# HGRN2 recurrence levels: half-size diagonal blocks for the small levels, and the top level's evacuation moved to the scalar engine

A Trainium2 kernel in raw Bass, reviewed for correctness before it was run.

## The reference

~~~python
import jax, jax.numpy as jnp
from jax import lax
import numpy as np
D_MODEL = 2048
BATCH = 1
SEQ = 256
DEPTH = 1
RMS_EPS = 1e-6
ROPE_THETA = 10000.0
MIX_WIDTH = D_MODEL
HG_WIDTH = MIX_WIDTH // 2
HG_DK = 128
HG_DV = 128
HG_HEADS = HG_WIDTH // HG_DV
HG_CHUNK = 64
NSA_WIDTH = MIX_WIDTH - HG_WIDTH
NSA_DH = 64
NSA_HEADS = NSA_WIDTH // NSA_DH
NSA_KV = 2
NSA_REP = NSA_HEADS // NSA_KV
CMP_LEN = 32
CMP_STRIDE = 16
CMP_HIDDEN = 256
SEL_LEN = 64
SEL_TOP = 16
WINDOW = 512
Q_BLOCK = 128
MEM_LEN = 256
X_HEADS = 4
X_DH = 128
D_FF = ((8 * D_MODEL // 3) + 255) // 256 * 256
IN_SIZES = (HG_HEADS * HG_DK, HG_HEADS * HG_DK, HG_WIDTH, HG_WIDTH,
            NSA_WIDTH,
            NSA_KV * NSA_DH, NSA_KV * NSA_DH,
            NSA_KV * NSA_DH, NSA_KV * NSA_DH,
            NSA_KV * NSA_DH, NSA_KV * NSA_DH,
            NSA_HEADS * 3)
D_IN = sum(IN_SIZES)
kernel_name = "hybrid_hgrn2_nsa_macaron_layer"
def rmsnorm(x, w):
    xf = x.astype(jnp.float32)
    y = xf * lax.rsqrt(jnp.mean(xf * xf, axis=-1, keepdims=True) + RMS_EPS)
    return (y * w.astype(jnp.float32)).astype(x.dtype)
def swiglu(h, w_gate, w_up, w_down):
    return (jax.nn.silu(h @ w_gate) * (h @ w_up)) @ w_down
def rope(t, positions):
    half = t.shape[-1] // 2
    inv = ROPE_THETA ** (-jnp.arange(half, dtype=jnp.float32) / half)
    ang = positions.astype(jnp.float32)[..., None] * inv
    cos, sin = jnp.cos(ang)[:, :, None, :], jnp.sin(ang)[:, :, None, :]
    tf = t.astype(jnp.float32)
    t1, t2 = tf[..., :half], tf[..., half:]
    return jnp.concatenate([t1 * cos - t2 * sin, t2 * cos + t1 * sin], axis=-1).astype(t.dtype)
def masked_softmax(s, mask):
    s = jnp.where(mask, s.astype(jnp.float32), -jnp.inf)
    m = jnp.max(s, axis=-1, keepdims=True)
    m = jnp.where(jnp.isfinite(m), m, 0.0)
    e = jnp.where(mask, jnp.exp(s - m), 0.0)
    return e / jnp.maximum(jnp.sum(e, axis=-1, keepdims=True), 1e-30)
def hgrn2_mix(q, f_logit, i, g, lb, norm_w):
    B, S = q.shape[:2]
    nc = S // HG_CHUNK
    lb = lb.reshape(HG_HEADS, HG_DK)
    f = lb + (1.0 - lb) * jax.nn.sigmoid(f_logit.astype(jnp.float32))
    logf = jnp.log(f)
    k = 1.0 - f
    def chunks(t, d):
        return t.astype(jnp.float32).reshape(B, nc, HG_CHUNK, HG_HEADS, d).transpose(1, 0, 3, 2, 4)
    causal = jnp.tril(jnp.ones((HG_CHUNK, HG_CHUNK), dtype=bool))[:, :, None]
    def step(state, inp):
        qc, kc, lfc, vc = inp
        b = jnp.cumsum(lfc, axis=2)
        o_inter = jnp.einsum('bhck,bhkv->bhcv', qc * jnp.exp(b), state)
        diff = b[:, :, :, None, :] - b[:, :, None, :, :]
        decay = jnp.exp(jnp.where(causal, diff, -jnp.inf))
        att = jnp.einsum('bhtk,bhsk,bhtsk->bhts', qc, kc, decay)
        o_intra = jnp.einsum('bhts,bhsv->bhtv', att, vc)
        b_last = b[:, :, -1:, :]
        new_state = jnp.exp(b_last[:, :, 0, :])[..., None] * state + \
            jnp.einsum('bhsk,bhsv->bhkv', kc * jnp.exp(b_last - b), vc)
        return new_state, o_inter + o_intra
    state0 = jnp.zeros((B, HG_HEADS, HG_DK, HG_DV), jnp.float32)
    _, o = lax.scan(step, state0, (chunks(q, HG_DK), chunks(k, HG_DK), chunks(logf, HG_DK), chunks(i, HG_DV)))
    o = o.transpose(1, 0, 3, 2, 4).reshape(B, S, HG_HEADS, HG_DV)
    o = o * lax.rsqrt(jnp.mean(o * o, axis=-1, keepdims=True) + RMS_EPS)
    o = o.reshape(B, S, HG_WIDTH) * norm_w.astype(jnp.float32) * jax.nn.silu(g.astype(jnp.float32))
    return o.astype(q.dtype)
def nsa_mix(q, kc_tok, vc_tok, ks, vs, kw, vw, gate_logits, pe, ck_w1, ck_w2, cv_w1, cv_w2):
    B, S = q.shape[:2]
    G, R, dh = NSA_KV, NSA_REP, NSA_DH
    scale = dh ** -0.5
    n_cmp = (S - CMP_LEN) // CMP_STRIDE + 1
    n_sel = S // SEL_LEN
    n_top = min(SEL_TOP, n_sel)
    n_qb = S // Q_BLOCK
    cidx = jnp.arange(n_cmp)[:, None] * CMP_STRIDE + jnp.arange(CMP_LEN)[None, :]
    def compress(tok, w1, w2):
        blocks = tok[:, cidx] + pe[None, None, :, None, :]
        blocks = blocks.transpose(0, 1, 3, 2, 4).reshape(B, n_cmp, G, CMP_LEN * dh)
        return (jax.nn.silu(blocks @ w1) @ w2).transpose(0, 2, 1, 3)
    kc = compress(kc_tok, ck_w1, ck_w2)
    vc = compress(vc_tok, cv_w1, cv_w2)
    c_start = jnp.arange(n_cmp) * CMP_STRIDE
    cmp_end = c_start + CMP_LEN - 1
    s_start = jnp.arange(n_sel) * SEL_LEN
    overlap = jnp.clip(jnp.minimum(c_start[:, None] + CMP_LEN, s_start[None, :] + SEL_LEN)
                       - jnp.maximum(c_start[:, None], s_start[None, :]), 0, None).astype(jnp.float32) / CMP_LEN
    to_bg = lambda t: t.transpose(0, 2, 1, 3)
    ksb = to_bg(ks).reshape(B, G, n_sel, SEL_LEN, dh)
    vsb = to_bg(vs).reshape(B, G, n_sel, SEL_LEN, dh)
    kw_pad = jnp.pad(to_bg(kw), ((0, 0), (0, 0), (WINDOW, 0), (0, 0)))
    vw_pad = jnp.pad(to_bg(vw), ((0, 0), (0, 0), (WINDOW, 0), (0, 0)))
    qg = q.reshape(B, S, G, R, dh).transpose(0, 2, 3, 1, 4)
    bidx = jnp.arange(B)[:, None, None, None]
    gidx = jnp.arange(G)[None, :, None, None]
    blk_ids = jnp.arange(n_sel)
    def block(qb_i):
        q0 = qb_i * Q_BLOCK
        qb = lax.dynamic_slice_in_dim(qg, q0, Q_BLOCK, axis=3)
        tpos = q0 + jnp.arange(Q_BLOCK)
        s_c = jnp.einsum('bgrqd,bgnd->bgrqn', qb, kc) * scale
        p_c = masked_softmax(s_c, cmp_end[None, :] <= tpos[:, None])
        o_c = jnp.einsum('bgrqn,bgnd->bgrqd', p_c.astype(vc.dtype), vc)
        imp = jnp.einsum('bgrqn,nj->bgqj', p_c, overlap)
        cur = tpos // SEL_LEN
        forced = (blk_ids[None, :] == 0) | (blk_ids[None, :] == cur[:, None]) | (blk_ids[None, :] == cur[:, None] - 1)
        future = blk_ids[None, :] > cur[:, None]
        score = jnp.where(forced, jnp.inf, jnp.where(future, -jnp.inf, imp))
        _, sel = lax.top_k(score, n_top)
        k_sel = ksb[bidx, gidx, sel]
        v_sel = vsb[bidx, gidx, sel].reshape(B, G, Q_BLOCK, n_top * SEL_LEN, dh)
        tok = sel[..., None] * SEL_LEN + jnp.arange(SEL_LEN)
        mask_s = (tok <= tpos[None, None, :, None, None]).reshape(B, G, 1, Q_BLOCK, n_top * SEL_LEN)
        s_s = jnp.einsum('bgrqd,bgqntd->bgrqnt', qb, k_sel).reshape(B, G, R, Q_BLOCK, n_top * SEL_LEN) * scale
        p_s = masked_softmax(s_s, mask_s)
        o_s = jnp.einsum('bgrqm,bgqmd->bgrqd', p_s.astype(v_sel.dtype), v_sel)
        kwb = lax.dynamic_slice_in_dim(kw_pad, q0, Q_BLOCK + WINDOW, axis=2)
        vwb = lax.dynamic_slice_in_dim(vw_pad, q0, Q_BLOCK + WINDOW, axis=2)
        kpos = q0 - WINDOW + jnp.arange(Q_BLOCK + WINDOW)
        dpos = tpos[:, None] - kpos[None, :]
        mask_w = (dpos >= 0) & (dpos < WINDOW) & (kpos[None, :] >= 0)
        s_w = jnp.einsum('bgrqd,bgkd->bgrqk', qb, kwb) * scale
        p_w = masked_softmax(s_w, mask_w)
        o_w = jnp.einsum('bgrqk,bgkd->bgrqd', p_w.astype(vwb.dtype), vwb)
        return jnp.stack([o_c, o_s, o_w], axis=0)
    outs = lax.map(block, jnp.arange(n_qb))
    outs = outs.transpose(1, 2, 0, 5, 3, 4, 6).reshape(3, B, S, NSA_HEADS, dh)
    gates = jax.nn.sigmoid(gate_logits.reshape(B, S, NSA_HEADS, 3)).transpose(3, 0, 1, 2)[..., None]
    o = jnp.sum(gates.astype(outs.dtype) * outs, axis=0)
    return o.reshape(B, S, NSA_WIDTH)
def mem_cross_attn(h, m, wq, wk, wv, wo):
    B, S, _ = h.shape
    M = m.shape[1]
    q = (h @ wq).reshape(B, S, X_HEADS, X_DH)
    k = (m @ wk).reshape(B, M, X_HEADS, X_DH)
    v = (m @ wv).reshape(B, M, X_HEADS, X_DH)
    s = jnp.einsum('bshd,bmhd->bhsm', q, k) * (X_DH ** -0.5)
    p = jax.nn.softmax(s.astype(jnp.float32), axis=-1).astype(v.dtype)
    o = jnp.einsum('bhsm,bmhd->bshd', p, v).reshape(B, S, X_HEADS * X_DH)
    return o @ wo
def setup_inputs(seed: int = 0) -> dict:
    key = jax.random.key(seed)
    k = jax.random.split(key, 30)
    f32 = jnp.float32
    L = DEPTH
    def w(kk, shape, fan_in):
        return jax.random.normal(kk, shape, f32) * fan_in ** -0.5
    def gain(kk, shape):
        return 1.0 + 0.01 * jax.random.normal(kk, shape, f32)
    x = jax.random.normal(k[0], (BATCH, SEQ, D_MODEL), f32)
    mem = jax.random.normal(k[1], (BATCH, MEM_LEN, D_MODEL), f32)
    positions = (jax.random.randint(k[2], (BATCH, 1), 0, 1024, dtype=jnp.int32)
                 + jnp.arange(SEQ, dtype=jnp.int32)[None, :]).astype(jnp.int32)
    return {
        'x': x, 'mem': mem, 'positions': positions,
        'ffn1_norm': gain(k[3], (L, D_MODEL)),
        'ffn1_w_gate': w(k[4], (L, D_MODEL, D_FF), D_MODEL),
        'ffn1_w_up': w(k[5], (L, D_MODEL, D_FF), D_MODEL),
        'ffn1_w_down': w(k[6], (L, D_FF, D_MODEL), D_FF),
        'mix_norm': gain(k[7], (L, D_MODEL)),
        'w_in': w(k[8], (L, D_MODEL, D_IN), D_MODEL),
        'hgrn_lb_logits': 0.5 * jax.random.normal(k[9], (L + 1, HG_HEADS * HG_DK), f32),
        'hgrn_out_norm': gain(k[10], (L, HG_WIDTH)),
        'nsa_cmp_pe': 0.1 * jax.random.normal(k[11], (L, CMP_LEN, NSA_DH), f32),
        'nsa_cmp_k_w1': w(k[12], (L, CMP_LEN * NSA_DH, CMP_HIDDEN), CMP_LEN * NSA_DH),
        'nsa_cmp_k_w2': w(k[13], (L, CMP_HIDDEN, NSA_DH), CMP_HIDDEN),
        'nsa_cmp_v_w1': w(k[14], (L, CMP_LEN * NSA_DH, CMP_HIDDEN), CMP_LEN * NSA_DH),
        'nsa_cmp_v_w2': w(k[15], (L, CMP_HIDDEN, NSA_DH), CMP_HIDDEN),
        'w_out': w(k[16], (L, MIX_WIDTH, D_MODEL), MIX_WIDTH),
        'xattn_norm': gain(k[17], (L, D_MODEL)),
        'mem_norm': gain(k[18], (L, D_MODEL)),
        'xattn_wq': w(k[19], (L, D_MODEL, X_HEADS * X_DH), D_MODEL),
        'xattn_wk': w(k[20], (L, D_MODEL, X_HEADS * X_DH), D_MODEL),
        'xattn_wv': w(k[21], (L, D_MODEL, X_HEADS * X_DH), D_MODEL),
        'xattn_wo': w(k[22], (L, X_HEADS * X_DH, D_MODEL), X_HEADS * X_DH),
        'ffn2_norm': gain(k[23], (L, D_MODEL)),
        'ffn2_w_gate': w(k[24], (L, D_MODEL, D_FF), D_MODEL),
        'ffn2_w_up': w(k[25], (L, D_MODEL, D_FF), D_MODEL),
        'ffn2_w_down': w(k[26], (L, D_FF, D_MODEL), D_FF),
        'final_norm': gain(k[27], (D_MODEL,)),
    }
def reference(x, mem, positions, ffn1_norm, ffn1_w_gate, ffn1_w_up, ffn1_w_down, mix_norm, w_in,
              hgrn_lb_logits, hgrn_out_norm, nsa_cmp_pe, nsa_cmp_k_w1, nsa_cmp_k_w2, nsa_cmp_v_w1,
              nsa_cmp_v_w2, w_out, xattn_norm, mem_norm, xattn_wq, xattn_wk, xattn_wv, xattn_wo,
              ffn2_norm, ffn2_w_gate, ffn2_w_up, ffn2_w_down, final_norm):
    B, S, _ = x.shape
    lb_all = jnp.cumsum(jax.nn.softmax(hgrn_lb_logits.astype(jnp.float32), axis=0), axis=0)
    split_at = [int(v) for v in np.cumsum(IN_SIZES)[:-1]]
    kv_heads = lambda t: t.reshape(B, S, NSA_KV, NSA_DH)
    for l in range(DEPTH):
        x = x + 0.5 * swiglu(rmsnorm(x, ffn1_norm[l]), ffn1_w_gate[l], ffn1_w_up[l], ffn1_w_down[l])
        h = rmsnorm(x, mix_norm[l])
        hq, hf, hi, hg, nq, nkc, nvc, nks, nvs, nkw, nvw, ngate = jnp.split(h @ w_in[l], split_at, axis=-1)
        o_hg = hgrn2_mix(hq.reshape(B, S, HG_HEADS, HG_DK), hf.reshape(B, S, HG_HEADS, HG_DK),
                         hi.reshape(B, S, HG_HEADS, HG_DV), hg, lb_all[l], hgrn_out_norm[l])
        o_nsa = nsa_mix(rope(nq.reshape(B, S, NSA_HEADS, NSA_DH), positions),
                        rope(kv_heads(nkc), positions), kv_heads(nvc),
                        rope(kv_heads(nks), positions), kv_heads(nvs),
                        rope(kv_heads(nkw), positions), kv_heads(nvw), ngate,
                        nsa_cmp_pe[l], nsa_cmp_k_w1[l], nsa_cmp_k_w2[l], nsa_cmp_v_w1[l], nsa_cmp_v_w2[l])
        x = x + jnp.concatenate([o_hg, o_nsa], axis=-1) @ w_out[l]
        x = x + mem_cross_attn(rmsnorm(x, xattn_norm[l]), rmsnorm(mem, mem_norm[l]),
                               xattn_wq[l], xattn_wk[l], xattn_wv[l], xattn_wo[l])
        x = x + 0.5 * swiglu(rmsnorm(x, ffn2_norm[l]), ffn2_w_gate[l], ffn2_w_up[l], ffn2_w_down[l])
    return rmsnorm(x, final_norm)
_drawn_inputs = setup_inputs
def setup_inputs(seed=0):
    import zlib
    import numpy as np
    out = dict(_drawn_inputs(seed))
    spreads = {}
    factors = {'ffn1_norm': 8.0,
     'mix_norm': 6.747,
     'hgrn_out_norm': 25.608,
     'nsa_cmp_pe': 10.021,
     'xattn_norm': 23.284,
     'mem_norm': 24.875,
     'ffn2_norm': 61.256,
     'final_norm': 31.838}
    for name, (base, spread) in spreads.items():
        noise = np.random.default_rng([zlib.crc32(name.encode()), seed]).standard_normal(out[name].shape)
        drawn = base * np.exp(spread * noise) if base else spread * noise
        out[name] = __import__('jax').numpy.asarray(drawn.astype(out[name].dtype))
    for name, factor in factors.items():
        out[name] = (out[name] * factor).astype(out[name].dtype)
    return out
~~~

## The kernel before

This version passed the check below.

Parts that the change does not touch are left out, as marked.

~~~python
from contextlib import ExitStack
import concourse.bass as bass
from concourse import mybir
P = 128
F32 = mybir.dt.float32
F32R = mybir.dt.float32r
I32 = mybir.dt.int32
U8 = mybir.dt.uint8
ALU = mybir.AluOpType
ACT = mybir.ActivationFunctionType
AX_X = mybir.AxisListType.X
D = 2048
SEQ = 256
NT = SEQ // P
MEM = 256
EPS = 1e-6
D_FF = 5632
HG_HEADS, HG_D = 8, 128
HG_W = HG_HEADS * HG_D
NSA_HEADS, NSA_KV, DH = 16, 2, 64
REP = NSA_HEADS // NSA_KV
CMP_LEN, CMP_STRIDE, CMP_HIDDEN = 32, 16, 256
N_CMP = (SEQ - CMP_LEN) // CMP_STRIDE + 1
CPAD = 16
X_HEADS, X_DH = 4, 128
D_IN = 4 * HG_W + NSA_HEADS * DH + 6 * NSA_KV * DH + NSA_HEADS * 3
C_NSA = 4 * HG_W
C_KV = NSA_HEADS * DH
C_GATE = C_KV + 6 * NSA_KV * DH
W_NSA = C_GATE + NSA_HEADS * 3
W_Z = (W_NSA + 63) // 64 * 64
NEG = -1e30
TWO_PI = 6.283185307179586
PI_A = 6.28125
PI_B = 0.00193500518798828125
PI_C = TWO_PI - PI_A - PI_B
ROUND = 12582912.0
NW = 512
KT_U = 2
SLOTS = 4
KD = D // P
KF = D_FF // P
U_G = KD // KT_U
U_D = KF // KT_U
FF_CHUNKS = D_FF // NW
D_CHUNKS = D // NW
IN_GROUPS = ([(C_NSA + C_KV, NW), (C_NSA + C_KV + NW, D_IN - C_NSA - C_KV - NW),
# ... lines 48 to 51 left out
U_IN = U_DN1 + U_D * D_CHUNKS
CMP = -1
MID = ([(g, j) for g in range(5) for j in range(U_G)] + [(5, j) for j in range(6)]
       + [(CMP, j) for j in range(U_G)] + [(5, j) for j in range(6, U_G)]
       + [(g, j) for g in range(6, len(IN_GROUPS)) for j in range(U_G)])
OUT_ORDER = ([(n, j) for n in (0, 1) for j in (4, 5)] + [(n, j) for n in (0, 1) for j in (6, 7)]
             + [(n, j) for n in (2, 3) for j in (4, 5, 6, 7)])
OUT_NSA = len(OUT_ORDER)
OUT_COLS = (2, 3, 0, 1)
OUT_ORDER += [(n, j) for n in OUT_COLS for j in range(4)]
U_CMP = U_IN + MID.index((CMP, 0))
U_OUT = U_IN + len(MID)
FILL_ROPE, FILL_ROPED, FILL_Q, FILL_K, FILL_CMP = 1, 2, 2, 2, U_G
FILL_HID, FILL_KV, FILL_SC, FILL_PC = 2, 2, 2, 4
_LEFT = (len(MID) - 4 * U_G - 8 * FILL_ROPE - FILL_ROPED - FILL_Q - FILL_K - FILL_CMP - FILL_HID - FILL_KV - FILL_SC
         - FILL_PC)
SLOTS_U, SLOTS_ALL = 32, 36
ITEM_UNITS = [_LEFT * (i + 1) // SLOTS_U - _LEFT * i // SLOTS_U for i in range(SLOTS_U)]
HG_STEPS = 3 + 2 * 7
HG_FILL = (0, 1, 2, 4, 7, 10, 13, 16)
assert U_IN + 4 * U_G + 8 * FILL_ROPE + FILL_ROPED + FILL_Q + FILL_K == U_CMP
U_MEMK = U_OUT + U_G * D_CHUNKS
U_XQ = U_MEMK + U_G
U_MEMV = U_XQ + U_G
U_XO = U_MEMV + U_G
U_XOG = X_HEADS // KT_U
MEMT_AT = (7, 9, 13, 15)
U_GU2 = U_XO + U_XOG * D_CHUNKS
GATE2 = -2
XO_GATE = ((0, 0), (0, 1), (1, 0), (1, 1), (2, 0), (2, 1), (GATE2, 0), (GATE2, 1), (3, 0), (3, 1))
assert len(XO_GATE) == U_XOG * D_CHUNKS + 2
U_DN2 = U_GU2 + 2 * U_G * FF_CHUNKS
U_END = U_DN2 + U_D * D_CHUNKS
B_H1 = 0
B_MIXN = B_H1 + FF_CHUNKS
B_MIX = B_MIXN + 4
B_XAN = B_MIX + 2
B_KX = B_XAN + 4
# ... lines 90 to 92 left out
V_ROWS = 120
N_F1, N_MEM, N_MIX, N_XA, N_F2, N_FIN = range(6)
LEVELS = [1, 2, 4, 8, 16, 32, 64]
def layer_program(nc, a, c, out):
    with ExitStack() as ctx:
        def sem(name):
            return ctx.enter_context(nc.semaphore(name))
        arena = ctx.enter_context(nc.sbuf_tensor("arena", [P, 206 * 1024], U8))
# ... lines 101 to 213 left out
        OX = 40
        MEM_T = 28
        psum = ctx.enter_context(nc.psum_tensor("psum", [P, 8, 512], F32))
# ... lines 217 to 270 left out
        sc_done = sem("sc_done")
        sc_ready = sem("sc_ready")
        ec_ready = sem("ec_ready")
        pc_ready = sem("pc_ready")
        pc_turned = sem("pc_turned")
        pcT_ready = sem("pcT_ready")
        gates_ready = sem("gates_ready")
        s_done = sem("s_done")
        s_taken = sem("s_taken")
        e_ready = sem("e_ready")
        p_ready = sem("p_ready")
        p_turned = sem("p_turned")
        pT_ready = sem("pT_ready")
        pv_done = sem("pv_done")
        o_hi = sem("o_hi")
        o_taken = sem("o_taken")
        x_part = sem("x_part")
        f_turned = sem("f_turned")
        f_sig = sem("f_sig")
        hq_turned = sem("hq_turned")
        hq_taken = sem("hq_taken")
        kf_ready = sem("kf_ready")
        dg_done = sem("dg_done")
        dg_taken = sem("dg_taken")
        qk_ready = sem("qk_ready")
        lv_done = sem("lv_done")
        lv_taken = sem("lv_taken")
        cross_done = sem("cross_done")
        cross_taken = sem("cross_taken")
        ho_done = sem("ho_done")
        ho_sq = sem("ho_sq")
        ho_gated = sem("ho_gated")
        ho_var = sem("ho_var")
        ho_std = sem("ho_std")
        g_silu = sem("g_silu")
        mix_ready = sem("mix_ready")
        qx_ready = sem("qx_ready")
        qx_turned = sem("qx_turned")
        qx_taken = sem("qx_taken")
        xs_done = sem("xs_done")
        xm_ready = sem("xm_ready")
        xe_ready = sem("xe_ready")
        xp_ready = sem("xp_ready")
        xp_turned = sem("xp_turned")
        xpT_ready = sem("xpT_ready")
        xo_done = sem("xo_done")
        xo_hi = sem("xo_hi")
        xo_lo = sem("xo_lo")
        fin_ready = sem("fin_ready")
        fin_sq = sem("fin_sq")
        fin_row = sem("fin_row")
        fn_loaded = sem("fn_loaded")
        fn_applied = sem("fn_applied")
        out_scaled = sem("out_scaled")
        out_ready = sem("out_ready")
        stored = sem("stored")
        block = ctx.enter_context(nc.Block())
        def cols(w, j, c0, width):
            return w[KT_U * P * j:KT_U * P * (j + 1), c0:c0 + width].rearrange("(k p) n -> p k n", p=P)
        def dyn_cols(w, j, chunk):
            return w[KT_U * P * j:KT_U * P * (j + 1), bass.ts(chunk, NW)].rearrange("(k p) n -> p k n", p=P)
        @block.sync
        def _(sp):
# ... lines 334 to 373 left out
            for i, (g, j) in enumerate(MID):
                if i == 2 * U_G:
                    sp.wait_ge(z_ready, 1)
                    sp.dma_start(lvl_f32[:], c["lvl_mask"]).then_inc(mask_loaded, 16)
                src = cols(a["cw1"], j, 0, NW) if g == CMP else cols(a["w_in"], j, *IN_GROUPS[g])
                load(U_IN + i, (U_IN + i) % SLOTS, src)
# ... lines 380 to 400 left out
            for i, (c0, c1) in enumerate(((0, NW), (NW, D - NW))):
                sp.wait_ge(out_ready, i + 1)
                sp.dma_start(out[0:P, c0:c1], x[:, 0, c0:c1]).then_inc(stored, 16)
                sp.wait_ge(out_scaled, i + 1)
                sp.dma_start(out[P:SEQ, c0:c1], x[:, 1, c0:c1]).then_inc(stored, 16)
            for t in range(NT):
                sp.wait_ge(out_ready, t + 3)
# ... lines 408 to 410 left out
        def _(act):
# ... lines 412 to 416 left out
            def split(u, slot, turn_no, first=False):
                act.wait_ge(w_loaded[slot], 16 * turn_no)
                if not first:
                    act.wait_ge(unit_done, u - (SLOTS - 1))
                nc.scalar.activation(w_hi[:, slot], w_raw[:, slot], ACT.Copy).then_inc(w_hi_ready, 1)
            def step(u):
                if u + SLOTS < U_END:
# ... lines 424 to 429 left out
            def take(b, pos, dst, kt, scale=None, junk=None):
                act.wait_ge(turned, b + 1)
                if scale is None:
                    nc.scalar.activation(dst[:, kt:kt + 4, :] if isinstance(kt, int) else dst[:, bass.ts(kt[0], 4), :],
                                         turn[pos], ACT.Copy).then_inc(turn_hi, 1)
                    return
                for j in range(4):
# ... lines 437 to 530 left out
            def ffn_down(u0, norm, b_h, b_x, s_x, xr):
                for n in range(D_CHUNKS):
# ... lines 533 to 551 left out
                    if b_x is None and n == D_CHUNKS - 1:
                        nc.scalar.activation(std[:, norm, :], rstd[:, N_F2, :], ACT.Sqrt)
                        for t in range(NT):
                            act.wait_ge(fin_ready, t + 1)
                            nc.scalar.activation(sg[:, t, :], x[:, t, n * NW:(n + 1) * NW], ACT.Square,
                                                 accum_out=ss[:, norm, t, n:n + 1]).then_inc(fin_sq, 1)
                        return
                    act.wait_ge(x_ready, xr + n + 1)
                    squares(x, norm, n)
# ... lines 561 to 572 left out
            for b in range(2):
                act.wait_ge(q_turned, b + 1)
                nc.scalar.activation(qT[:, 4 * b:4 * b + 4, :], turn[b], ACT.Copy).then_inc(q_taken, 1)
            fill(FILL_Q)
            act.wait_ge(k_turned, 1)
            nc.scalar.activation(kT[:].rearrange("p b g s -> p (b g) s"), turn[0], ACT.Copy).then_inc(k_taken, 1)
            act.wait_ge(blk_ready, 1)
            nc.scalar.activation(blk_hi[:], blk[:], ACT.Copy).then_inc(blk_hi_ready, 1)
            fill(FILL_K)
            fill(FILL_CMP)
# ... lines 583 to 594 left out
            nc.scalar.activation(pcT[0:REP * N_CMP], psum[0:REP * N_CMP, 6, :].rearrange("p (t g s) -> p t g s", t=NT, g=2),
                                 ACT.Copy).then_inc(pcT_ready, 1)
            def width(i):
                return P if i < 8 else 2 * P
            def exps(i):
                t, h0 = i // 8, 2 * (i % 8)
                act.wait_ge(s_taken, i + 1)
                for hh in range(2):
                    for b in range(2):
                        w = width(i)
                        r = prob[i % 3][:, hh, b * w:(b + 1) * w]
                        last = nc.scalar.activation(r, r, ACT.Exp, scale=DH ** -0.5,
                                                    bias=mx[:, t, h0 + hh, b:b + 1],
                                                    accum_out=sm[:, t, h0 + hh, b:b + 1])
                last.then_inc(e_ready, 1)
            def takeT(m):
                act.wait_ge(p_turned, m + 1)
                if m >= 2:
                    act.wait_ge(pv_done, m - 1)
                w = 2 * width(m // 2)
                nc.scalar.activation(probT[:, m % 2, 0:w], psum[:, 6, 0:w], ACT.Copy).then_inc(pT_ready, 1)
            hg_at = [0]
            def recurrence_step():
                k = hg_at[0]
                hg_at[0] += 1
                if k == 0:
                    for b in range(2):
                        act.wait_ge(f_turned, b + 1)
                        nc.scalar.activation(fT[:, 4 * b:4 * b + 4, :], hturn[b], ACT.Sigmoid).then_inc(f_sig, 1)
                elif k == 1:
                    for b in range(2):
                        act.wait_ge(hq_turned, b + 1)
                        nc.scalar.activation(qfT[:, 4 * b:4 * b + 4, :], hturn[b], ACT.Copy).then_inc(hq_taken, 1)
                elif k == 2:
                    act.wait_ge(z_ready, len(IN_GROUPS))
                    for t in range(NT):
                        last = nc.scalar.activation(z_ig[:, t, HG_W:], z_ig[:, t, HG_W:], ACT.Silu)
                    last.then_inc(g_silu, 1)
            out_at = [0]
            def out_fill(n):
                for _ in range(n):
                    step(U_OUT + out_at[0])
                    out_at[0] += 1
            def slot(q):
                if q < SLOTS_U:
                    fill(ITEM_UNITS[q])
                else:
                    out_fill(1)
            def take_o(k):
                t, g = k // 2, k % 2
                act.wait_ge(pv_done, REP * (k + 1))
                nc.scalar.activation(nsa_hi[:, 4 * g:4 * g + 4, t * P:(t + 1) * P],
                                     psum[:, 7, :].rearrange("p (j s) -> p j s", s=P), ACT.Copy).then_inc(o_hi, 1)
            for i in range(18):
                slot(2 * i)
                if i >= 2:
                    takeT(2 * i - 4)
                if i >= 6 and i % 4 == 2:
                    take_o(i // 4 - 1)
                if i < 16:
                    exps(i)
                slot(2 * i + 1)
                if i >= 2:
                    takeT(2 * i - 3)
            take_o(3)
            for k in range(HG_STEPS):
# ... lines 661 to 664 left out
            nc.scalar.activation(att_x[:].rearrange("p h s -> p (h s)"),
                                 psum[:, 6:8, :].rearrange("p b n -> p (b n)"), ACT.Copy).then_inc(cross_taken, 1)
            out_fill(1)
            for t in range(NT):
# ... lines 669 to 698 left out
            for j in range(U_G):
                step(U_XQ + j)
                if j == 2:
                    act.wait_ge(turned, B_KX + 1)
                    nc.scalar.activation(kxT[:, 0:2, :], turn[0][:, 0:2, :], ACT.Copy).then_inc(turn_hi, 1)
            step(U_MEMV)
            step(U_MEMV + 1)
            act.wait_ge(qx_turned, 1)
            nc.scalar.activation(qxT[:], turn[0], ACT.Copy).then_inc(qx_taken, 1)
            step(U_MEMV + 2)
            for h in range(X_HEADS):
# ... lines 710 to 723 left out
            act.wait_ge(unit_done, U_MEMV + U_G)
            nc.scalar.activation(vx[:, 1, :], pair[0][:, 1, :], ACT.Copy, scale=rstd[:, N_MEM, 1:2]).then_inc(vx_ready, 1)
            step(U_MEMV + 7)
            for i in range(2):
# ... lines 728 to 751 left out
        def _(dve):
# ... lines 753 to 972 left out
            for t in range(NT):
# ... lines 974 to 981 left out
                link(nc.vector.tensor_reduce(cm, p3, AX_X, ALU.max))
                nc.vector.tensor_tensor(p3, p3, cm.unsqueeze(2).broadcast_to(sh), ALU.subtract).then_inc(sc_ready, 1)
            for t in range(NT):
                p3 = pc[:, t, :].rearrange("p (h n) -> p h n", n=N_CMP)
# ... lines 986 to 991 left out
                link(nc.vector.tensor_tensor(cs, cs, gate[:, t, :, 0], ALU.mult))
                nc.vector.tensor_tensor(p3, p3, cs.unsqueeze(2).broadcast_to(sh), ALU.mult).then_inc(pc_ready, 1)
            fill(FILL_PC)
            def maxima(i):
# ... lines 996 to 1000 left out
                for hh in range(2):
                    for b in range(2):
                        last = nc.vector.tensor_tensor_reduce(
                            out=prob[i % 3][:, hh, b * w:(b + 1) * w], in0=psum[:, 4 + hh, b * w:(b + 1) * w],
                            in1=causal[:, SEQ - w:SEQ], scale=1.0, scalar=-3e38, op0=ALU.add, op1=ALU.max,
                            accum_out=mx[:, t, h0 + hh, b:b + 1])
                link(last)
                nc.vector.tensor_scalar(mx[:, t, h0:h0 + 2, :], mx[:, t, h0:h0 + 2, :], -DH ** -0.5, None, ALU.mult)\
                  .then_inc(s_taken, 1)
            def weigh(i):
# ... lines 1011 to 1016 left out
                link(nc.vector.tensor_tensor(r, r, gate[:, t, h0:h0 + 2, 1:3], ALU.mult))
                for hh in range(2):
                    for b in range(2):
                        p = prob[i % 3][:, hh, b * w:(b + 1) * w]
                        last = nc.vector.tensor_scalar(p, p, rc[:, t, h0 + hh, b:b + 1], None, ALU.mult)
                last.then_inc(p_ready, 1)
            def take_o(k):
# ... lines 1024 to 1043 left out
            def recurrence_step():
                k = hg_at[0]
                hg_at[0] += 1
                if k == 0:
                    return
                if k == 1:
                    dve.wait_ge(f_sig, 2)
# ... lines 1051 to 1053 left out
                    link(last)
                    nc.vector.tensor_scalar(kgT[:], fT[:], -1.0, 1.0, ALU.mult, ALU.add).then_inc(kf_ready, 1)
                    return
                if k == 2:
                    for b in range(4):
                        dve.wait_ge(dg_done, b + 1)
                        nc.vector.tensor_tensor(att[:, 2 * b:2 * b + 2].rearrange("p h t s -> p (h t) s"),
                                                psum[:, 4 + b, :].rearrange("p (c s) -> p c s", s=P),
                                                ident[:].unsqueeze(1).broadcast_to([P, 4, P]), ALU.mult)\
                          .then_inc(dg_taken, 1)
                    for half in range(2):
                        hs = slice(4 * half, 4 * half + 4)
                        nc.vector.tensor_tensor(qfT[:, hs], qfT[:, hs], fT[:, hs], ALU.mult).then_inc(qk_ready, 1)
                    dve.wait_ge(mask_loaded, 16)
                    link(nc.vector.tensor_copy(lvl_mask[:], lvl_f32[:]))
                    return
                n = k - 3
                l, half = n // 2, n % 2
                m = LEVELS[l]
                hs = slice(4 * half, 4 * half + 4)
                dve.wait_ge(qk_ready, n + 1)
                dve.wait_ge(lv_done, n + 1)
                q4 = qfT[:, hs].rearrange("p h (b x m) -> p (h b) x m", x=2, m=m)
                k4 = kgT[:, hs].rearrange("p h (b x m) -> p (h b) x m", x=2, m=m)
                t4 = tots[m][:, hs].rearrange("p h (b x) -> p (h b) x", x=2)
                nb = HG_HEADS // 2 * SEQ // (2 * m)
                if m < LEVELS[-1]:
                    nc.vector.tensor_tensor(tots[2 * m][:, hs].rearrange("p h b -> p (h b)"),
                                            t4[:, :, 0], t4[:, :, 1], ALU.mult)
                nc.vector.tensor_tensor(q4[:, :, 1, :], q4[:, :, 1, :],
                                        t4[:, :, 0].unsqueeze(2).broadcast_to([P, nb, m]), ALU.mult)
                nc.vector.tensor_tensor(k4[:, :, 0, :], k4[:, :, 0, :],
                                        t4[:, :, 1].unsqueeze(2).broadcast_to([P, nb, m]),
                                        ALU.mult).then_inc(qk_ready, 1)
                if l:
                    dve.wait_ge(lv_taken, n - 1)
                a5 = att[:, hs].rearrange("p h t (b x m) -> p (h t) b x m", x=2, m=m)
                m4 = lvl_mask[:, l, :].rearrange("p (b m) -> p b m", m=m).unsqueeze(1)
                nc.vector.copy_predicated(
                    a5[:, :, :, 1, :], m4.broadcast_to([P, 8, P // (2 * m), m]),
                    psum[:, 4 + n % 4, :].rearrange("p (c b m) -> p c b m", c=8, m=m)).then_inc(lv_taken, 1)
            def slot(q):
                if q < SLOTS_U:
                    fill(ITEM_UNITS[q])
                else:
                    out_fill(1)
            for i in range(18):
                if i < 16:
                    maxima(i)
                slot(2 * i)
                if i >= 6 and i % 4 == 2 and i < 18:
                    take_o(i // 4 - 1)
                if 1 <= i < 17:
                    weigh(i - 1)
                slot(2 * i + 1)
            take_o(3)
            for k in range(HG_STEPS):
                recurrence_step()
                if k - 1 in HG_FILL:
                    out_fill(1)
            out_fill(2)
            dve.wait_ge(g_silu, 1)
            for t in range(NT):
                dve.wait_ge(ho_sq, t + 1)
                link(nc.vector.tensor_reduce(hst[:, 0, t, :], fT[:, 4 * t:4 * t + 4, :].rearrange("p h (x d) -> p (h x) d", x=2),
                                             AX_X, ALU.add))
                nc.vector.tensor_scalar(hst[:, 1, t], hst[:, 0, t], 1.0 / HG_D, EPS, ALU.mult, ALU.add).then_inc(ho_var, 1)
                nc.vector.tensor_tensor(z_ig[:, t, HG_W:], z_ig[:, t, HG_W:],
                                        psum[:, 4 + 2 * t:6 + 2 * t, :].rearrange("p b n -> p (b n)"), ALU.mult)\
                  .then_inc(ho_gated, 1)
            for t in range(NT):
# ... lines 1125 to 1127 left out
                o3v = z_ig[:, t, HG_W:].rearrange("p (h d) -> p h d", d=HG_D)
                last = nc.vector.tensor_tensor(o3v, o3v, hst[:, 3, t, :].unsqueeze(2).broadcast_to([P, HG_HEADS, HG_D]),
                                               ALU.mult)
            last.then_inc(mix_ready, 1)
# ... lines 1132 to 1227 left out
        def _(pe):
            def unit(u, slot, hi, khi, lo, klo, dst, width, first, last):
                pe.wait_ge(w_lo_ready, u + 1)
                for kk in range(KT_U):
                    for t in range(NT):
                        ts = slice(t * P, (t + 1) * P)
                        passes = ((hi[:, khi + kk, ts], w_hi), (hi[:, khi + kk, ts], w_lo), (lo[:, klo + kk, ts], w_hi))
                        for n, (act_t, w) in enumerate(passes):
                            mm = nc.tensor.matmul(dst[:, t, 0:width], act_t, w[:, slot, kk, 0:width],
                                                  start=(first and kk == 0 and n == 0),
                                                  stop=(last and kk == KT_U - 1 and n == 2))
                mm.then_inc(unit_done, 1)
            def batch(b, pos, src, wait_taken=True):
                if wait_taken:
                    pe.wait_ge(turn_lo, b)
# ... lines 1243 to 1301 left out
            def fill(n):
                for _ in range(n):
# ... lines 1304 to 1306 left out
                    if g == CMP:
# ... lines 1308 to 1310 left out
                        for kk in range(KT_U):
                            for n_, (tok, w) in enumerate(((blk_hi, w_hi), (blk_hi, w_lo), (blk_lo, w_hi))):
                                mm = nc.tensor.matmul(psum[0:66, 0, :], tok[:, 2 * j + kk, :], w[:, u % SLOTS, kk, :],
                                                      start=(j == 0 and kk == 0 and n_ == 0),
                                                      stop=(j == U_G - 1 and kk == KT_U - 1 and n_ == 2))
                        mm.then_inc(unit_done, 1)
                        continue
                    if j == 0:
# ... lines 1319 to 1342 left out
            for b in range(2):
                for g in range(NSA_KV):
                    for t in range(NT):
                        k0 = C_KV + 256 * (b + 1) + g * DH
                        for half in range(2):
                            mm = nc.tensor.matmul(turn[0][half * DH:(half + 1) * DH, 2 * b + g, t * P:(t + 1) * P],
                                                  z_n[:, t, k0:k0 + DH], ident[:], start=True, stop=True)
            mm.then_inc(k_turned, 1)
            pe.wait_ge(q_taken, 2)
            for xk in range(2):
                for g in range(NSA_KV):
                    for t in range(NT):
                        for par in range(2):
                            c0 = (2 * xk + g) * P + t * (P // 2)
                            k0 = C_KV + xk * 128 + g * DH
                            mm = nc.tensor.matmul(psum[par * DH:(par + 1) * DH, 6, c0:c0 + P // 2],
                                                  z_n[:, t, k0:k0 + DH], ident[:, par::2], start=True, stop=True)
            mm.then_inc(tok_turned, 1)
            fill(FILL_K)
            pe.wait_ge(blk_lo_ready, 1)
# ... lines 1363 to 1375 left out
            for g in range(NSA_KV):
                for k in range(2):
                    mm = nc.tensor.matmul(psum[0:REP * N_CMP, 5, 64 + g * DH:64 + (g + 1) * DH], hid_rep[:, k, g, :],
                                          w2[:, 1, k, :], start=(k == 0), stop=(k == 1))
            mm.then_inc(kvc_done, 1)
            fill(FILL_SC)
            pe.wait_ge(kvc_ready, 1)
            for t in range(NT):
                for h in range(NSA_HEADS):
                    r = slice((h % 2) * DH, (h % 2 + 1) * DH)
                    c0 = (t * REP + h // 2) * N_CMP
                    mm = nc.tensor.matmul(psum[:, 6 + h % 2, c0:c0 + N_CMP], qT[r, h // 2, t * P:(t + 1) * P],
                                          kcT[r, (h // REP) * CPAD:(h // REP) * CPAD + N_CMP], start=True, stop=True)
                mm.then_inc(sc_done, 1)
            fill(FILL_PC)
            for t in range(NT):
# ... lines 1392 to 1397 left out
            def scores(i):
                t, h0 = i // 8, 2 * (i % 8)
                w = P if t == 0 else 2 * P
                if i:
                    pe.wait_ge(s_taken, i)
                for hh in range(2):
                    h = h0 + hh
                    r = slice((h % 2) * DH, (h % 2 + 1) * DH)
                    for b in range(2):
                        mm = nc.tensor.matmul(psum[:, 4 + hh, b * w:(b + 1) * w], qT[r, h // 2, t * P:(t + 1) * P],
                                              kT[r, b, h // REP, 0:w], start=True, stop=True)
                mm.then_inc(s_done, 1)
            def turn_p(m):
                i, hh = m // 2, m % 2
                w = P if i < 8 else 2 * P
                pe.wait_ge(p_ready, i + 1)
# ... lines 1414 to 1417 left out
                for k in range(2 * w // P):
                    tr = nc.tensor.transpose(psum[:, 6, k * P:(k + 1) * P], prob[i % 3][:, hh, k * P:(k + 1) * P], ident[:])
                tr.then_inc(p_turned, 1)
            def values(i):
# ... lines 1422 to 1426 left out
                if r == 0:
                    if k:
                        pe.wait_ge(o_taken, k)
                    for j in range(REP // 2):
                        nc.tensor.matmul(psum[:, 7, j * P:(j + 1) * P], v_blk[0:REP * N_CMP, g, j * P:(j + 1) * P],
                                         pcT[0:REP * N_CMP, t, g, :], start=(j == 0), stop=False,
                                         skip_group_check=True)
                for b in range(2):
                    for kk in range(nk):
                        for hh in range(2):
                            c0 = C_KV + 256 * (b + 1) + 128 + g * DH
                            mm = nc.tensor.matmul(psum[hh * DH:(hh + 1) * DH, 7, (r // 2) * P:(r // 2 + 1) * P],
                                                  z_n[:, kk, c0:c0 + DH],
                                                  probT[:, hh, (b * nk + kk) * P:(b * nk + kk + 1) * P], start=False,
                                                  stop=(b == 1 and kk == nk - 1), skip_group_check=True)
                mm.then_inc(pv_done, 2)
            hg_at = [0]
            def recurrence_step():
                k = hg_at[0]
                hg_at[0] += 1
                if k == 0:
                    pe.wait_ge(z_ready, len(IN_GROUPS))
                if k < 2:
                    for b in range(2):
# ... lines 1451 to 1454 left out
                        for j in range(4):
                            for t in range(NT):
                                c0 = (HG_W if k == 0 else 0) + (4 * b + j) * HG_D
                                tr = nc.tensor.transpose(hturn[b][:, j, t * P:(t + 1) * P],
                                                         z_qf[:, t, c0:c0 + HG_D], ident[:])
                        tr.then_inc(f_turned if k == 0 else hq_turned, 1)
                    return
                if k == 2:
                    pe.wait_ge(kf_ready, 1)
                    pe.wait_ge(hq_taken, 2)
                    for b in range(4):
                        for hh in range(2):
                            for t in range(NT):
                                h, ts = 2 * b + hh, slice(t * P, (t + 1) * P)
                                mm = nc.tensor.matmul(psum[:, 4 + b, (2 * hh + t) * P:(2 * hh + t + 1) * P],
                                                      kgT[:, h, ts], qfT[:, h, ts], start=True, stop=True)
                        mm.then_inc(dg_done, 1)
                    return
                n = k - 3
                half, m = n % 2, LEVELS[n // 2]
                pe.wait_ge(qk_ready, n + 1)
                if n < 4:
                    pe.wait_ge(dg_taken, n + 1)
                else:
                    pe.wait_ge(lv_taken, n - 3)
                for hh in range(4):
                    h = 4 * half + hh
                    for t in range(NT):
                        q_late = qfT[:, h, t * P:(t + 1) * P].rearrange("p (b x m) -> p b x m", x=2, m=m)[:, :, 1, :]
                        c0 = (2 * hh + t) * (P // 2)
                        mm = nc.tensor.matmul(psum[:, 4 + n % 4, c0:c0 + P // 2].rearrange("p (b m) -> p b m", m=m),
                                              kgT[:, h, t * P:(t + 1) * P], q_late, start=True, stop=True)
                mm.then_inc(lv_done, 1)
            out_at = [0]
            def out_fill(n):
                for _ in range(n):
                    i = out_at[0]
                    c, j = OUT_ORDER[i]
                    u = U_OUT + i
                    out_at[0] += 1
                    if i < OUT_NSA:
                        if j % 2 == 0:
                            pe.wait_ge(o_taken, 3 if j == 4 else 4)
                            if c >= 2 and j == 4:
                                pe.wait_ge(x_part, c - 1)
                            if c < 2 and j == 4:
                                pe.wait_ge(z_ready, len(IN_GROUPS) - 1 + c)
                        unit(u, u % SLOTS, nsa_hi, 2 * (j - 4), nsa_lo[j // 6], 2 * (j % 2), pair[c % 2], NW,
                             j == 4, c < 2 and j == 7)
                        continue
                    if j == 0 and c < 2:
                        pe.wait_ge(x_ready, 4 + c + 1)
                    if c == OUT_COLS[0] and j % 2 == 0:
                        pe.wait_ge(turn_lo, B_MIX + j // 2 + 1)
                    unit(u, u % SLOTS, mix_hi, 2 * j, mix_lo, 2 * j, pair[c % 2], NW, c < 2 and j == 0, j == 3)
            def slot(q):
                if q < SLOTS_U:
                    fill(ITEM_UNITS[q])
                else:
                    out_fill(1)
            for i in range(18):
                if i < 16:
                    scores(i)
                slot(2 * i)
                if i >= 2:
                    turn_p(2 * i - 4)
                    if i > 2:
                        values(i - 3)
                slot(2 * i + 1)
                if i >= 2:
                    turn_p(2 * i - 3)
            values(15)
            for k in range(HG_STEPS):
                recurrence_step()
                if k in HG_FILL:
                    out_fill(1)
            pe.wait_ge(qk_ready, 2 * len(LEVELS) + 2)
            pe.wait_ge(lv_taken, 2 * len(LEVELS) - 2)
            for h in range(HG_HEADS):
                mm = nc.tensor.matmul(psum[:, 6 + h // 4, (h % 4) * P:(h % 4 + 1) * P], kgT[:, h, 0:P],
                                      qfT[:, h, P:SEQ], start=True, stop=True)
            mm.then_inc(cross_done, 1)
            out_fill(1)
            pe.wait_ge(lv_taken, 2 * len(LEVELS))
            for t in range(NT):
                if t:
                    pe.wait_ge(cross_taken, 1)
                for h in range(HG_HEADS):
                    dst = psum[:, 4 + 2 * t + h // 4, (h % 4) * P:(h % 4 + 1) * P]
                    vs = slice(h * HG_D, (h + 1) * HG_D)
                    mm = nc.tensor.matmul(dst, att[:, h, t, :], z_ig[:, t, vs], start=True, stop=(t == 0))
                    if t == 1:
                        mm = nc.tensor.matmul(dst, att_x[:, h, :], z_ig[:, 0, vs], start=False, stop=True)
                mm.then_inc(ho_done, 1)
            out_fill(2)
            pe.wait_ge(mix_ready, 1)
            for m in range(2):
                batch(B_MIX + m, m,
                      lambda j, t: z_ig[:, t, HG_W + (4 * m + j) * P:HG_W + (4 * m + j + 1) * P], False)
            out_fill(1)
            for i in range(D_CHUNKS):
                out_fill(3)
                if i:
                    pe.wait_ge(x_ready, 4 + i)
                    batch(B_XAN + i - 1, 0, x_tiles(OUT_COLS[i - 1]))
                out_fill(1)
            pe.wait_ge(x_ready, 4 + 3)
            for j in range(U_G):
                if j % 2 == 0:
                    pe.wait_ge(memt_lo, j // 2 + 1)
                u = U_MEMK + j
# ... lines 1566 to 1585 left out
            for h in range(X_HEADS):
                for t in range(NT):
                    tr = nc.tensor.transpose(turn[0][:, h, t * P:(t + 1) * P], qx[:, t, h * X_DH:(h + 1) * X_DH], ident[:])
            tr.then_inc(qx_turned, 1)
            value_unit(2)
            pe.wait_ge(qx_taken, 1)
            for h in range(X_HEADS):
                for t in range(NT):
                    mm = nc.tensor.matmul(psum[:, 4 + h, t * MEM:(t + 1) * MEM], qxT[:, h, t * P:(t + 1) * P],
                                          kxT[:, h, :], start=True, stop=True)
                mm.then_inc(xs_done, 1)
            value_unit(3)
            value_unit(4)
            for h in range(X_HEADS):
                pe.wait_ge(xp_ready, h + 1)
                for k in range(MEM // P):
                    for t in range(NT):
                        tr = nc.tensor.transpose(psum[:, 4 + h, k * SEQ + t * P:k * SEQ + (t + 1) * P],
                                                 px[:, h, t, k * P:(k + 1) * P], ident[:])
                tr.then_inc(xp_turned, 1)
# ... lines 1606 to 1609 left out
            for h in range(X_HEADS):
                pe.wait_ge(xpT_ready, max(h + 1, 2))
                for k in range(MEM // P):
                    mm = nc.tensor.matmul(turn[0][:, h, :], vx[:, k, h * X_DH:(h + 1) * X_DH], pxT[:, h, k, :],
                                          start=(k == 0), stop=(k == 1))
                if h % 2:
                    mm.then_inc(xo_done, 1)
            for i, (n, j) in enumerate(XO_GATE):
                u = U_XO + i
# ... lines 1619 to 1663 left out
def kernel(**inputs):
# ... lines 1665 to 1684 left out
    for name, value in laid.items():
        arrays["in_" + name] = np.ascontiguousarray(value)
        given[name] = nc.dram_tensor("in_" + name, arrays["in_" + name].shape,
                                     mybir.dt.from_np(arrays["in_" + name].dtype), kind="ExternalInput").ap()
    for name, value in constants().items():
        arrays["c_" + name] = value
        tables[name] = nc.dram_tensor("c_" + name, value.shape, mybir.dt.from_np(value.dtype),
                                      kind="ExternalInput").ap()
    out = nc.dram_tensor("out", (SEQ, D), F32, kind="ExternalOutput").ap()
# ... lines 1694 to 1697 left out
~~~

## The change

The level-by-level build of the intra-tile attention matrix `att` computed all 128 key rows against the 64 late queries at every level, although a level below 64 only fills the two 64x64 diagonal blocks. The change multiplies only those blocks, each at its own half of the PSUM partitions, so the moving columns per matmul and the `copy_predicated` columns halve. At level 64 every key of the first half meets every query of the second. That block therefore needs no mask, and ScalarE copies it, signalled by a new semaphore `lv_top`, which takes two large copies off VectorE.

~~~diff
--- before.py
+++ after.py
@@ -294,8 +294,9 @@
         dg_taken = sem("dg_taken")
         qk_ready = sem("qk_ready")
         lv_done = sem("lv_done")
         lv_taken = sem("lv_taken")
+        lv_top = sem("lv_top")
         cross_done = sem("cross_done")
         cross_taken = sem("cross_taken")
         ho_done = sem("ho_done")
         ho_sq = sem("ho_sq")
@@ -629,8 +630,15 @@
                     act.wait_ge(z_ready, len(IN_GROUPS))
                     for t in range(NT):
                         last = nc.scalar.activation(z_ig[:, t, HG_W:], z_ig[:, t, HG_W:], ACT.Silu)
                     last.then_inc(g_silu, 1)
+                elif k >= 15:
+                    n, half = k - 3, (k - 3) % 2
+                    act.wait_ge(dg_taken, 4)
+                    act.wait_ge(lv_done, n + 1)
+                    nc.scalar.activation(att[0:P // 2, 4 * half:4 * half + 4, :, P // 2:P].rearrange("p h t s -> p (h t) s"),
+                                         psum[0:P // 2, 4 + n % 4, :].rearrange("p (c s) -> p c s", s=P // 2),
+                                         ACT.Copy).then_inc(lv_top, 1)
             out_at = [0]
             def out_fill(n):
                 for _ in range(n):
                     step(U_OUT + out_at[0])
@@ -1086,13 +1094,18 @@
                                         t4[:, :, 1].unsqueeze(2).broadcast_to([P, nb, m]),
                                         ALU.mult).then_inc(qk_ready, 1)
                 if l:
                     dve.wait_ge(lv_taken, n - 1)
-                a5 = att[:, hs].rearrange("p h t (b x m) -> p (h t) b x m", x=2, m=m)
-                m4 = lvl_mask[:, l, :].rearrange("p (b m) -> p b m", m=m).unsqueeze(1)
-                nc.vector.copy_predicated(
-                    a5[:, :, :, 1, :], m4.broadcast_to([P, 8, P // (2 * m), m]),
-                    psum[:, 4 + n % 4, :].rearrange("p (c b m) -> p c b m", c=8, m=m)).then_inc(lv_taken, 1)
+                if m == P // 2:
+                    return
+                for s in range(2):
+                    rows, qs = slice(s * P // 2, (s + 1) * P // 2), slice(s * P // 4, (s + 1) * P // 4)
+                    a6 = att[rows, hs].rearrange("p h t (s b x m) -> p (h t) s b x m", s=2, x=2, m=m)
+                    m4 = lvl_mask[rows, l, qs].rearrange("p (b m) -> p b m", m=m).unsqueeze(1)
+                    last = nc.vector.copy_predicated(
+                        a6[:, :, s, :, 1, :], m4.broadcast_to([P // 2, 8, P // (4 * m), m]),
+                        psum[rows, 4 + n % 4, 0:2 * P].rearrange("p (c b m) -> p c b m", c=8, m=m))
+                last.then_inc(lv_taken, 1)
             def slot(q):
                 if q < SLOTS_U:
                     fill(ITEM_UNITS[q])
                 else:
@@ -1479,12 +1492,19 @@
                     pe.wait_ge(lv_taken, n - 3)
                 for hh in range(4):
                     h = 4 * half + hh
                     for t in range(NT):
-                        q_late = qfT[:, h, t * P:(t + 1) * P].rearrange("p (b x m) -> p b x m", x=2, m=m)[:, :, 1, :]
-                        c0 = (2 * hh + t) * (P // 2)
-                        mm = nc.tensor.matmul(psum[:, 4 + n % 4, c0:c0 + P // 2].rearrange("p (b m) -> p b m", m=m),
-                                              kgT[:, h, t * P:(t + 1) * P], q_late, start=True, stop=True)
+                        if m == P // 2:
+                            c0 = (2 * hh + t) * m
+                            mm = nc.tensor.matmul(psum[0:m, 4 + n % 4, c0:c0 + m], kgT[:, h, t * P:t * P + m],
+                                                  qfT[:, h, t * P + m:(t + 1) * P], start=True, stop=True)
+                            continue
+                        for s in range(2):
+                            r0, c0 = t * P + s * P // 2, (2 * hh + t) * (P // 4)
+                            q_late = qfT[:, h, r0:r0 + P // 2].rearrange("p (b x m) -> p b x m", x=2, m=m)[:, :, 1, :]
+                            mm = nc.tensor.matmul(
+                                psum[s * P // 2:(s + 1) * P // 2, 4 + n % 4, c0:c0 + P // 4].rearrange("p (b m) -> p b m", m=m),
+                                kgT[:, h, r0:r0 + P // 2], q_late, start=True, stop=True)
                 mm.then_inc(lv_done, 1)
             out_at = [0]
             def out_fill(n):
                 for _ in range(n):
@@ -1534,9 +1554,9 @@
                 mm = nc.tensor.matmul(psum[:, 6 + h // 4, (h % 4) * P:(h % 4 + 1) * P], kgT[:, h, 0:P],
                                       qfT[:, h, P:SEQ], start=True, stop=True)
             mm.then_inc(cross_done, 1)
             out_fill(1)
-            pe.wait_ge(lv_taken, 2 * len(LEVELS))
+            pe.wait_ge(lv_top, 2)
             for t in range(NT):
                 if t:
                     pe.wait_ge(cross_taken, 1)
                 for h in range(HG_HEADS):
~~~

## The check

The check is the build for the chip, then a run in the instruction-level simulator with its race detector on. The run must end, and the outputs must be finite and agree with the reference within bounds. The ways it can end:

A. it passes
B. a data race: two accesses to the same memory (SBUF, PSUM or DRAM) that nothing orders, a PSUM bank conflict among them
C. a semaphore race: a wait that different increments can meet, or an increment or clear that is not ordered with a wait and can change what the wait sees
D. deadlock or hang: instructions wait on each other for ever, whether the build finds the cycle, the simulator stops, or the run times out
E. NaN or inf turns up in an output or on the way
F. wrong values: finite, but they differ from the reference by more than the check allows
G. a read of memory that was never written or still holds another tile's data, or an access out of bounds
H. the build refuses the kernel: no space, an operand or instruction that the hardware rules do not allow, or a check of the builder such as low-precision accumulation
I. the chip stops the program with an error

## The review, before the run

**Semaphore counts.** VectorE now returns at `if m == P // 2` before it increments `lv_taken`, so that semaphore ends at 12 instead of 14.
- The visible waits are `n - 3` on PE (at most 10), `n - 1` on VectorE (at most 12, at n=13), and `2 * len(LEVELS) - 2` = 12 before the cross product. All can be reached.
- The one wait for 14 became `pe.wait_ge(lv_top, 2)`. ScalarE gives exactly two increments, at k=15 and k=16, since `HG_STEPS` is 17.
- `qk_ready` is still incremented before the early return, so it reaches 2+14 = 16, which is what the cross product waits for.

**Deadlock.** ScalarE at k=15 waits for `lv_done` 13.
- PE at n=12 needs `qk_ready` 13, which is VectorE up to n=10, and `lv_taken` 9. Neither needs ScalarE's new work.
- n=13 needs `qk_ready` 14, which VectorE gives at n=11 before its copies.
- The visible weight units run ahead: `split` waits on `unit_done, u - (SLOTS - 1)`. No cycle was found through `out_fill`.

**PSUM banks.** Level n uses bank 4 + n%4.
- n=12 and n=13 use banks 4 and 5. Their previous readers, n=8 and n=9, are covered by `lv_taken` 9 and 10.
- ScalarE reads banks 4 and 5 after `lv_done` n+1. PE next writes them in the t=0 output product, after `lv_top` 2.
- The cross product writes banks 6 and 7, last read at n=10 and n=11, after `lv_taken` 12.
- The two VectorE copies per level share one increment on the later one, a pattern `weigh` already uses.

**`att` between ScalarE and VectorE.** This place deserves the least trust.
- ScalarE writes `att[0:64, heads, :, 64:128]`. The earlier write to those bytes is the identity multiply, ordered by `act.wait_ge(dg_taken, 4)`.
- VectorE's n=10 copy may still be running when ScalarE starts n=12 on the same heads. For s=0 it writes rows 0..63, columns 32..63. For s=1 it writes rows 64..127, columns 96..127.
- No byte is shared, though the ranges interleave along the free dimension. Only a detector that takes bounding ranges would object.
- PE reads `att` after both `lv_taken` 12 and `lv_top` 2. The lower-left block keeps the zeros of the identity multiply.

**Shapes for m < 64.** Each (hh, t) gives 64/(2m) blocks of m, which is 32 columns at `(2 * hh + t) * (P // 4)`. Eight of them fill columns 0..255, matching `0:2 * P` with c=8.
- `a6[:, :, s, :, 1, :]` is [64, 8, 32/m, m]. The mask slice of 32 columns gives [64, 32/m, m], broadcast over 8.
- At m=32 the block count is 1, which is legal. The late-column order (b, m) splits cleanly, because the first 32 late columns are the queries below 64.
- Both partition halves are written, so nothing unwritten is read.

**Level 64.** Eight times 64 columns fill rows 0..63 of the bank, and ScalarE reads exactly those. The (h t) merge has a uniform stride of 128. Every pair in that block is early key against late query, so a plain copy equals the old masked copy. The masked-out blocks of smaller levels were never selected before either.

**Operand rules.** A 64-row output at partition 64 with K=128 already appears in the `k_turned` matmuls. VectorE's mask, data and output start in the same partition half. The PSUM page of the Trainium skill says `first_mm` clears bits, not data, over the bank and the quadrants written. Starting s=1 after s=0 therefore loses nothing, and each product is a single matmul. The dtypes of `kgT` and `qfT` are not visible; a float32r pair at partition 64 would be the remaining build risk.

**`qfT`/`kgT` rescaling.** VectorE still waits for `lv_done` n+1 before changing them, at level 64 too. Numerics are otherwise the same products over the same K=128.

Chances: A 0.88, B 0.05, C 0.01, D 0.01, E 0.005, F 0.02, G 0.01, H 0.01, I 0.005.

Forecast: A

## The result

The version passed the check. It also gave the right result on a Trainium2 chip.

## An earlier try

An earlier version of this change failed with a semaphore race:

~~~text
SemaphoreRace: DVE (I-4284) waits for semaphore $190 lv_taken >= 11, which can be met by DVE (I-4267) (incremented it to 11) and also by Activation (I-2259) (incremented it to 13): on hardware the wait may pass after either.
~~~

From that version to this one:

~~~diff
--- before.py
+++ after.py
@@ -289,18 +289,19 @@
         f_sig = sem("f_sig")
         hq_turned = sem("hq_turned")
         hq_taken = sem("hq_taken")
         kf_ready = sem("kf_ready")
         dg_done = sem("dg_done")
         dg_taken = sem("dg_taken")
         qk_ready = sem("qk_ready")
         lv_done = sem("lv_done")
         lv_taken = sem("lv_taken")
+        lv_top = sem("lv_top")
         cross_done = sem("cross_done")
         cross_taken = sem("cross_taken")
         ho_done = sem("ho_done")
         ho_sq = sem("ho_sq")
         ho_gated = sem("ho_gated")
         ho_var = sem("ho_var")
         ho_std = sem("ho_std")
         g_silu = sem("g_silu")
         mix_ready = sem("mix_ready")
@@ -630,19 +631,19 @@
                     for t in range(NT):
                         last = nc.scalar.activation(z_ig[:, t, HG_W:], z_ig[:, t, HG_W:], ACT.Silu)
                     last.then_inc(g_silu, 1)
                 elif k >= 15:
                     n, half = k - 3, (k - 3) % 2
                     act.wait_ge(dg_taken, 4)
                     act.wait_ge(lv_done, n + 1)
                     nc.scalar.activation(att[0:P // 2, 4 * half:4 * half + 4, :, P // 2:P].rearrange("p h t s -> p (h t) s"),
                                          psum[0:P // 2, 4 + n % 4, :].rearrange("p (c s) -> p c s", s=P // 2),
-                                         ACT.Copy).then_inc(lv_taken, 1)
+                                         ACT.Copy).then_inc(lv_top, 1)
             out_at = [0]
             def out_fill(n):
                 for _ in range(n):
                     step(U_OUT + out_at[0])
                     out_at[0] += 1
             def slot(q):
                 if q < SLOTS_U:
                     fill(ITEM_UNITS[q])
                 else:
@@ -1548,19 +1549,19 @@
                 if k in HG_FILL:
                     out_fill(1)
             pe.wait_ge(qk_ready, 2 * len(LEVELS) + 2)
             pe.wait_ge(lv_taken, 2 * len(LEVELS) - 2)
             for h in range(HG_HEADS):
                 mm = nc.tensor.matmul(psum[:, 6 + h // 4, (h % 4) * P:(h % 4 + 1) * P], kgT[:, h, 0:P],
                                       qfT[:, h, P:SEQ], start=True, stop=True)
             mm.then_inc(cross_done, 1)
             out_fill(1)
-            pe.wait_ge(lv_taken, 2 * len(LEVELS))
+            pe.wait_ge(lv_top, 2)
             for t in range(NT):
                 if t:
                     pe.wait_ge(cross_taken, 1)
                 for h in range(HG_HEADS):
                     dst = psum[:, 4 + 2 * t + h // 4, (h % 4) * P:(h % 4 + 1) * P]
                     vs = slice(h * HG_D, (h + 1) * HG_D)
                     mm = nc.tensor.matmul(dst, att[:, h, t, :], z_ig[:, t, vs], start=True, stop=(t == 0))
                     if t == 1:
                         mm = nc.tensor.matmul(dst, att_x[:, h, :], z_ig[:, 0, vs], start=False, stop=True)
~~~

## Which parts matter

Each of these was run through the same check:

- the change without its part at lines 633 to 633 (from `out_at = [0]`) of the kernel before: deadlocked ("DeadlockException: Deadlock detected! / simulate(): machine quiescent with 52 timeline(s) still parked — deadlock: /   core 0 I-11366: parked on SemWait { wait: SyncWait { sync_type: semaphore, id: 96, ant_name: Some("barrier_Pool_Activation_PE_DVE_SP_gather"), wait_mode: sem_ge_imm, wait_value: Some(4), wait_reg: None }, receive_overhead_ns: 8 }")
- the change without its part at lines 1090 to 1094 (from `a5 = att[:, hs].rearrange("p h t (b x m) -> p (h t) b x m", x=2, m=m)`) of the kernel before: failed with a data race ("PsumBankConflict: PSUM bank conflict (core 0): Activation READ(psum) and the earlier DVE READ(psum) both use PSUM bank 4, partitions 0-31, and nothing orders them: the earlier instruction is DVE instruction #922 and engine Activation is only synchronized with DVE instructions through #913. Two engines may not access one 2048-byte PSUM bank within the same 32-partition quadrant at the same time, reads included and whether or not their bytes overlap (here partitions 0-127 on DVE and 0-63 on Activation): the bank is one single-ported RAM per partition and t")
- the change without its part at lines 1483 to 1486 (from `q_late = qfT[:, h, t * P:(t + 1) * P].rearrange("p (b x m) -> p b x m"`) of the kernel before: gave wrong values ("output 0 (1, 256, 2048): relative error 1.218e+00 (under 2e-2 is asked for); farthest at (0, 71, 774): 92.72748565673828 for -107.32656860351562")

## Why

**One engine per semaphore.** In this version only VectorE increments `lv_taken`. It does so for n=0 to 11 and then leaves at `if m == P // 2`, so the total is 12. ScalarE counts its two copies, at k=15 and k=16, on `lv_top`.

The earlier try put ScalarE's two increments on `lv_taken` as well, and the check refused it. VectorE's wait for 11 comes from `dve.wait_ge(lv_taken, n - 1)` at n=12, and it stands for VectorE's own copy at n=10. ScalarE at k=15 waits only for `dg_taken` 4 and `lv_done` 13.

PE's n=12 product behind `lv_done` 13 needs `qk_ready` 13 and `lv_taken` 9. VectorE gives that `qk_ready` at n=10 before its copies. ScalarE could therefore add its count while VectorE's later copies were unfinished.

By the count alone, PE's wait for `2 * len(LEVELS) - 2` = 12 before the cross product could have been met partly by ScalarE's increments. That wait covers banks 6 and 7, last read at n=10 and n=11. PE's wait for `qk_ready` 16 just before it also stands on a VectorE instruction queued behind those copies, so early reuse of the banks does not follow from the count alone. The tool reported the VectorE wait only.

**Banks 4 and 5 at level 64.** The n=12 and n=13 products go to banks 4 and 5, and ScalarE alone is meant to read them. VectorE's early return ensures that.

With the VectorE part left out, the old 128-partition copy also ran at level 64. The check reported a PSUM bank conflict on bank 4 between it and ScalarE's 64-partition read. Of ScalarE's two level-64 copies, the one at n=12 is the one that reads bank 4. VectorE's earlier level reads of that bank, the last at n=8, are covered by `lv_taken` 9, so the clash must be with its n=12 copy. PE's next writes to these banks follow `pe.wait_ge(lv_top, 2)`.

**That wait needs its increments.** In PE's code the wait stands after the recurrence loop. The only increments are in ScalarE's branch `elif k >= 15`. With that branch left out, nothing can raise `lv_top`, and the run deadlocked. The printed line shows an instruction parked at the all-engine barrier. It does not name `lv_top`; that link comes from the code.

**The layout is agreed between PE and VectorE.** Below level 64, PE writes 32 columns per head and tile at `(2 * hh + t) * (P // 4)`, in partitions chosen by s. VectorE reads `psum[rows, 4 + n % 4, 0:2 * P]` with eight groups of 32.

With PE's part left out, PE kept eight groups of 64 columns over all 128 partitions. VectorE then picked other heads' or queries' columns. Every access was still ordered, so the failure was wrong values, relative error 1.218. Level 64 itself would still have agreed with ScalarE's read, since the old product has the same 64-column groups.

**`att` shared by two engines.** ScalarE writes rows 0 to 63, columns 64 to 127. VectorE's level copies now write rows 0 to 63 in columns 0 to 63, and rows 64 to 127 in columns 64 to 127. No byte is common, so no order between them is needed. The identity multiply did write ScalarE's bytes, and `act.wait_ge(dg_taken, 4)` orders it. PE reads `att` after both `lv_taken` 12 and `lv_top` 2.

**Not settled.** No run removed the `dg_taken` wait. VectorE's waits on `lv_taken` at n=12 and n=13 now guard no copy of its own; whether they can go was not run. No timing is shown, so the saving is not measured here.

## On a chip

A simulator pass by itself leaves open how the hardware treats two matmuls with `start=True` into different partition halves of one bank. The PSUM page of the Trainium skill says the written-bits are cleared per bank and 32-partition quadrant, and each product here is a single matmul, so nothing should be lost. The chip run gave the right result, which agrees, though one run does not by itself prove the ordering.

## The review in hindsight

The forecast was right. The deciding steps were the count of `lv_taken` to 12, the exact two increments of `lv_top`, and the column arithmetic for levels below 64 and for level 64. The remark that ScalarE and VectorE share no byte of `att`, although their ranges interleave, also held: the race detector did not object.

One gap is real. Under semaphore counts the review asked whether every wait "can be reached". The earlier try shows that reaching a count is not enough: there the wait for 11 could be met by either engine. The property that removes that race in this version is that `lv_taken` has increments from VectorE alone and `lv_top` from ScalarE alone. The review's facts imply this, but it never says so, and it gave C a chance of 0.01 without that argument.

The matching of PE's and VectorE's columns was worked out with numbers, and the run without PE's part confirms that the result depended on it.

## What to carry to other kernels

When part of a loop's work moves to another engine, give that engine its own semaphore. For every remaining wait, ask which increments could meet it, not only whether the total is reached. Check that no read of the PSUM bank by the old engine is left unordered against the new engine's, since two unordered reads from different engines in one bank and quadrant already conflict. When a producer's PSUM layout changes, recompute the consumer's columns by hand, because a mismatch can be fully ordered and show only as wrong values.
